# A change to a kernel

A Trainium2 kernel in raw Bass. Each change is traced through the code before it is run; then its result is given, and at the end why.

## The inputs

From the reference program:

~~~python
D_MODEL = 1024
BATCH = 1
SEQ = 256
DEPTH = 1
DEC_BATCH = 8
DEC_SEQ = 1
PAST_LEN = 2048
PAGE_SIZE = 128
N_BRANCH = 4
BR_WIDTH = D_MODEL // 2
N_GROUPS = 4
GROUP_CH = BR_WIDTH // N_GROUPS
CHUNK = 128
CONV_B_WIDTH = 3
POOL_WINDOWS = (2, 4, 8, 16)
POOL_STATE = max(POOL_WINDOWS) - 1
CONF_WIDTH = 31
N_EXPERTS = 64
TOP_K = 8
N_EXPERT_GROUPS = 8
TOPK_GROUPS = 4
D_EXPERT = D_MODEL // 4
D_SHARED = D_EXPERT
ROUTED_SCALE = 2.5
EPS = 1e-6
A_COLS = 2 * BR_WIDTH
B_COLS = 3 * BR_WIDTH
C_COLS = BR_WIDTH
D_COLS = 2 * BR_WIDTH
G_COLS = N_BRANCH * D_MODEL
IN_COLS = A_COLS + B_COLS + C_COLS + D_COLS + G_COLS
IN_SPLITS = (A_COLS, A_COLS + B_COLS, A_COLS + B_COLS + C_COLS, A_COLS + B_COLS + C_COLS + D_COLS)
kernel_name = "hybrid_gated_conv_pool_chunkmlp_moe_decoder_step"
~~~

The reference program's inputs, by name, type and shape:

~~~text
x_prompt: float32 [1, 256, 1024]
x_sample: float32 [8, 1, 1024]
state_conv: float32 [1, 8, 2, 512]
state_pool: float32 [1, 8, 15, 512]
state_conf: float32 [1, 8, 30, 512]
c_prompt: float32 [1, 1024]
c_sample: float32 [8, 1024]
ada_w: float32 [1, 1024, 6144]
ada_b: float32 [1, 6144]
norm1_g: float32 [1, 1024]
norm2_g: float32 [1, 1024]
w_in: float32 [1, 1024, 8192]
sgu_ln_g: float32 [1, 512]
sgu_ln_b: float32 [1, 512]
sgu_w: float32 [1, 4, 128, 128]
sgu_b: float32 [1, 4, 128]
conv_w: float32 [1, 3, 512]
pool_w: float32 [1, 4, 128, 128]
pool_scale: float32 [1, 512]
conf_w: float32 [1, 31, 512]
conf_b: float32 [1, 512]
conf_ln_g: float32 [1, 512]
conf_ln_b: float32 [1, 512]
w_branch: float32 [1, 4, 512, 1024]
w_out: float32 [1, 1024, 1024]
router_w: float32 [1, 1024, 64]
router_bias: float32 [1, 64]
e_gate: float32 [1, 64, 1024, 256]
e_up: float32 [1, 64, 1024, 256]
e_down: float32 [1, 64, 256, 1024]
s_gate: float32 [1, 1024, 256]
s_up: float32 [1, 1024, 256]
s_down: float32 [1, 256, 1024]
final_g: float32 [1024]
~~~

## The kernel

This version passes the check below. Parts that the changes do not touch are left out, as marked.

~~~python
from contextlib import ExitStack
import numpy as np
import concourse.bass as bass
from concourse import mybir
F32 = mybir.dt.float32
F32R = mybir.dt.float32r
I32 = mybir.dt.int32
ALU = mybir.AluOpType
ACT = mybir.ActivationFunctionType
AX = mybir.AxisListType
P = 128
D = 1024
KT = D // P
# ... lines 14 to 16 left out
NS = 8
TOK = SEQ + NS
TILES = [(0, P), (P, P), (2 * P, NS)]
NC_ROWS = NS + 1
HC, HP, HF = 2, 15, 30
NE = 64
NG = 8
TOPG = 4
FE = D // 4
EPS = 1e-6
ROUTED_SCALE = 2.5
BLK = 512
UNIT = BLK // 2
RING = 4
NBANK = 8
# ... lines 32 to 102 left out
        return "z", j, 2 * h + q
    return "zg", (j - 8) // 2, 4 * (j % 2) + 2 * h + q
BIG = 4096.0
CAP = P
# ... lines 107 to 112 stand in the diff
                      conv_w, pool_w, pool_scale, conf_w, conf_b, conf_ln_g, conf_ln_b,
                      w_branch, w_out, router_w, router_bias, e_gate, e_up, e_down,
                      s_gate, s_up, s_down, final_g,
                      y_prompt, y_sample, conv_p, pool_p, conf_p, conv_s, pool_s, conf_s, chunk_v_s,
                      h_table, y_even, y_odd):
    with ExitStack() as ctx:
        def sb(name, shape, dt=F32):
            return ctx.enter_context(nc.sbuf_tensor(name, shape, dt))
        twins = {}
        def sb_twin(name, shape):
            t = sb(name, shape)
            at = nc.sbuf_base - 4 * int(np.prod(shape[1:]))
            twins[name] = nc.alloc_sbuf_tensor_at(name + "_r", shape, F32R, offset=at)
            return t
        def as_r(ap):
            return bass.AP(tensor=twins[ap.tensor.name], offset=ap.offset, ap=ap.ap)
        def sem(name):
            return ctx.enter_context(nc.semaphore(name))
        psum = ctx.enter_context(nc.psum_tensor("psum", [P, NBANK, 512], F32))
# ... lines 132 to 151 left out
        confH = take(CT * NS * HF).rearrange("p (c s h) -> p c s h", c=CT, h=HF)
        x_sb = sb("x_sb", [P, 3, D])
        xn = sb_twin("xn", [P, 3, D])
        hT = sb_twin("hT", [P, KT, TOK])
# ... lines 156 to 162 stand in the diff
        sgub = mid[:, 3616:4128].rearrange("p (g q) -> p g q", g=CT)
# ... lines 164 to 171 stand in the diff
        rtb = sb("rtb", [P, NE])
        cT = sb("cT", [P, KT, NC_ROWS])
        prm = sb("prm", [P, CT, NPROW])
        S1 = sb("S1", [P, KT, NC_ROWS])
# ... lines 176 to 209 left out
        hTf = hT[:, :, :].rearrange("p k t -> p (k t)")
# ... lines 211 to 213 left out
        st_conf, st_conv, st_pool = st_rows[:, 0, :], st_rows[:, 1, :], bc[:, 1, 0:BR]
        y_rows = mT[:, :, :].rearrange("p k t -> p (k t)")[:, 0:2 * D].rearrange("p (b d) -> p b d", b=2)
        xg = [xn[:, 0, :], xn[:, 1, :], xn[:, 2, :], bc[:, 2, :]]
# ... lines 217 to 219 left out
        stat = xnf[:, 0:2 * TOK].rearrange("p (a t) -> p a t", a=2)
        hT_hi = xnf[:, 784:784 + KT * TOK].rearrange("p (k t) -> p k t", k=KT)
        y_hi = early[:, AT_CGP:AT_CGP + CT * TOK].rearrange("p (c t) -> p c t", c=CT)
        m_hi = sg
# ... lines 224 to 248 stand in the diff
        scattered = [sem(f"scattered{b}") for b in range(2)]
        gu_full = [sem(f"gu_full{s}") for s in range(UNROLL)]
        down_full = [sem(f"down_full{s}") for s in range(UNROLL)]
        def col(c, r, n=P):
            return prm[0:n, c, r:r + 1]
        def await_full(eng, name):
            b, before = bank_of(name)
            eng.wait_ge(bank_full[b], before + 1)
            return psum[:, b, :]
        def free(ins, name):
            return ins.then_inc(bank_free[bank_of(name)[0]], 1)
        def await_freed(eng, name):
            b, before = bank_of(name)
            eng.wait_ge(bank_free[b], before + 1)
        def need(eng, sem_, value):
            if not isinstance(value, int) or value > 0:
                eng.wait_ge(sem_, value)
# ... lines 266 to 282 left out
            n = KT * UNIT // 2
            return high_room(u)[:, q * n:(q + 1) * n].rearrange("p (k n) -> p k n", k=CT if u[0] == "br" else KT)
        def await_unit(eng, u):
            i = UNIT_AT[u]
# ... lines 287 to 292 stand in the diff
        fin_y = wexp[:, 0:1, :].rearrange("p s n -> p (s n)").rearrange("p (t a d) -> p t a d", t=3, a=2)
        def extra_passes(eng, step):
            eng.wait_ge(S["cnt_ready"], 1)
            longest = eng.value_load(cnt_i[0:1, 0:1], min_val=0, max_val=TOK)
            with eng.If(longest > CAP):
                for r in range(1, ROUNDS):
                    with eng.Fori(0, NE) as e:
                        step(r, e, NE * (r - 1) + e)
        block = ctx.enter_context(nc.Block())
        @block.sync
        def _(sp):
            for i, u in enumerate(UNITS):
                if i >= RING:
                    await_full(sp, last_job(UNITS[i - RING], 1))
                sp.dma_start(unit_view(u), unit_source(*u)).then_inc(ring_full[i % RING], 16)
                if u == ("ada", 5, 1):
                    await_full(sp, "modT")
                    sp.dma_start(mod[:, :], ada_b[0:1, 2 * D:].to_broadcast([NC_ROWS, 4 * D])).then_inc(S["ld_mod2"], 16)
            sp.wait_ge(S["consts"], 2)
            for table in (y_even, y_odd):
                for t0, p, a in ((0, P, 2), (SEQ, NS, 1)):
                    sp.dma_start(table[t0:t0 + p * a].rearrange("(p a) (b c) -> p (a b) c", p=p, c=P),
                                 zeros[0:p, :].unsqueeze(1).to_broadcast([p, a * KT, P])).then_inc(S["tables_zero"], 16)
            await_full(sp, ("mix", MIX_ORDER[-1], 1))
            sp.dma_start(wexp[:, 1, 0:2048], s_gate[0].rearrange("(p k) f -> p (k f)", k=KT)).then_inc(S["sh_load"], 16)
            sp.dma_start(wexp[:, 1, 2048:4096], s_up[0].rearrange("(p k) f -> p (k f)", k=KT)).then_inc(S["sh_load"], 16)
            sp.dma_start(wexp[:, 1, 4096:6144], s_down[0].rearrange("(p j) n -> p (j n)", j=2)).then_inc(S["sh_load"], 16)
            def load_expert(e, s):
                sp.dma_start(wexp[:, s, 0:2048], gate_v[e]).then_inc(gu_full[s], 16)
                sp.dma_start(wexp[:, s, 2048:4096], up_v[e]).then_inc(gu_full[s], 16)
                sp.dma_start(wexp[:, s, 4096:6144], down_v[e]).then_inc(down_full[s], 16)
            load_expert(0, 0)
            load_expert(2, 2)
            load_expert(3, 3)
            await_full(sp, ("sy", 2, 1))
# ... lines 328 to 334 stand in the diff
                        sp.dma_start(wexp[:, s, base:base + n], view[bass.ds(UNROLL * i + s, 1)].rearrange("e p n -> (e p) n")).then_inc(f, 16)
            def extra(r, e, n):
# ... lines 337 to 343 stand in the diff
                for a, table in enumerate((y_even, y_odd)):
                    sp.dma_start(fin_y[0:n, t, a], table[t0:t0 + n]).then_inc(fin_ld[t], 16)
            for t, (t0, n) in enumerate(TILES):
                sp.wait_ge(S["fin_ready"], t + 1)
                dst = y_sample[:, 0, :] if t == 2 else y_prompt[0, t0:t0 + n, :]
                sp.dma_start(dst, x_sb[0:n, t, :]).then_inc(S["out_done"], 16)
            sp.wait_ge(S["out_done"], 3 * 16)
        @block.gpsimd
        def _(pool):
            n_chain = [0]
            def link(ins):
                n_chain[0] += 1
                ins.then_inc(S["pool_chain"], 1)
                pool.wait_ge(S["pool_chain"], n_chain[0])
# ... lines 358 to 367 left out
            g.affine_select(out=ident[:], in_=ident[:], compare_op=ALU.not_equal, fill=1.0, base=0,
                            pattern=[[-1, P]], channel_multiplier=1).then_inc(S["consts"], 1)
# ... lines 370 to 385 left out
            g.memset(sc[:], 0.0).then_inc(S["consts"], 1)
# ... lines 387 to 393 left out
            for c, u in enumerate(SPLIT):
                for q in range(2):
                    pool.wait_ge(S["w_hi"], 2 * c + q + 1)
                    g.tensor_tensor(out=as_r(low(u, q)), in0=low(u, q), in1=as_r(high(u, q)).bitcast(F32),
                                    op=ALU.subtract).then_inc(S["w_lo"], 1)
            for m, t in enumerate(MIX_ORDER):
                t0, n = TILES[t]
                pool.wait_ge(S["h2_ready"], m + 1)
                g.dma_start(h_table[t0:t0 + n], xn[0:n, t, :]).then_inc(S["h2_stored"], 16)
            pool.wait_ge(S["x2_ready"], 6)
            g.dma_start(fing, final_g.rearrange("(a d) -> a d", a=1).to_broadcast([P, D])).then_inc(S["ld_fin"], 16)
            pool.wait_ge(S["h2_stored"], 3 * 16)
            pool.wait_ge(S["tables_zero"], 4 * 16)
# ... lines 407 to 416 left out
            def scatter(i, j):
                e = UNROLL * i + j
                pool.wait_ge(S["scatter_row_ready"], e + 1)
                need(pool, scattered[j % 2], 16 * (2 * i + j // 2))
                pool.wait_ge(S["ys_act"], e + 1)
                pool.wait_ge(S["ys_dve"], e + 1)
                pool.sem_inc(S["dma_may_go"], 1)
# ... lines 424 to 435 stand in the diff
            body(0, first=True)
# ... lines 437 to 442 stand in the diff
            def extra(r, e, n):
                pool.wait_ge(S["x_idx"], n + 1)
                pool.sem_inc(S["dma_may_go"], 1)
                g.indirect_dma_start(out=xg[0], out_offset=None, in_=h_table,
                                     in_offset=bass.IndirectOffsetOnAxis(ap=idx[:, 0, 0:1].bitcast(mybir.dt.uint32), axis=0),
                                     bounds_check=last_token, oob_is_err=False).then_inc(S["x_gat"], 16)
                pool.wait_ge(S["x_y"], n + 1)
                pool.sem_inc(S["dma_may_go"], 1)
                g.indirect_dma_start(out=y_even, out_offset=bass.IndirectOffsetOnAxis(ap=idx[:, 0, 0:1].bitcast(mybir.dt.uint32), axis=0),
                                     in_=y_rows[:, 0, :], in_offset=None,
                                     bounds_check=last_token, oob_is_err=False, compute_op=ALU.add).then_inc(S["x_sc"], 16)
                pool.wait_ge(S["x_sc"], 16 * n + 16)
            extra_passes(pool, extra)
            pool.sem_inc(S["moe_done"], 1)
            for t in (1, 2):
                n = TILES[t][1]
                pool.wait_ge(fin_ld[t], 2 * 16)
                g.tensor_tensor(out=fin_y[0:n, t, 0], in0=fin_y[0:n, t, 0], in1=fin_y[0:n, t, 1], op=ALU.add).then_inc(S["fin_sum"], 1)
            pool.wait_ge(S["states_done"], 3 * 16)
            pool.wait_ge(S["v_stored"], 16)
            pool.wait_ge(S["st_stored"], 6 * 16)
        @block.tensor
        def _(pe):
            mm = nc.tensor.matmul
# ... lines 467 to 479 left out
            def mm3(out, a, b, start, stop):
                for x, y in ((0, 0), (0, 1), (1, 0)):
                    last = mm(out, a[x], b[y], start=start and x == y == 0, stop=stop and x == 1)
                return last
# ... lines 484 to 608 left out
            def turn_h(t):
                t0, n = TILES[t]
# ... lines 611 to 616 left out
            for m, t in enumerate(MIX_ORDER):
                t0, n = TILES[t]
# ... lines 619 to 636 left out
            pe.wait_ge(S["sh_load"], 48)
# ... lines 638 to 643 left out
            pe.wait_ge(S["sel_ready"], 1)
# ... lines 645 to 652 left out
            def token_list(i, j):
                e = UNROLL * i + j
                pe.wait_ge(S["oh_ready"], e + 1)
# ... lines 656 to 660 left out
                last.then_inc(S["list_done"], 1)
            claim("lists")
            token_list(0, 0)
            await_freed(pe, ("shared_up", 1))
            for m, (t, h) in enumerate([(t, h) for t in range(3) for h in range(2)]):
                t0, n = TILES[t]
                out = claim(("sy", t, h))
                for f in range(2):
                    last = mm(out[0:n, :], sh_actT[:, f, t0:t0 + n], w_dn[1][:, f, h * BLK:(h + 1) * BLK], start=(f == 0), stop=(f == 1))
                full(last, ("sy", t, h))
                if m < UNROLL - 1:
                    token_list(0, m + 1)
            for name in JOBS[-6:] + ["slot"]:
                await_freed(pe, name)
# ... lines 675 to 696 stand in the diff
                need(pe, S["actT_ready"], e)
                for h in range(2):
                    last = turn(psum[:, 2, h * P:(h + 1) * P], act[:, j % 2, h:FE:2], P)
                last.then_inc(S["tact_done"], 1)
# ... lines 701 to 722 stand in the diff
                        down(pi, pj)
                    if not last:
                        token_list(i + 1, j)
            turn_rows(0, 0)
            body(0, first=True)
            with pe.Fori(1, NE // UNROLL - 1) as i:
                body(i)
            body(NE // UNROLL - 1, last=True)
            turn_act(NE // UNROLL - 1, UNROLL - 1)
            down(NE // UNROLL - 1, UNROLL - 1)
            def extra(r, e, n):
                pe.wait_ge(S["x_oh"], n + 1)
                for t in range(3):
                    rhs = tab[:, t, :, :].rearrange("p e c -> p (e c)")[:, bass.ds(2 * e, 2)]
                    last = mm(psum[:, LIST_BANK, 0:2], oh[:, 0, t, :], rhs, start=(t == 0), stop=(t == 2))
                last.then_inc(S["x_list"], 1)
                pe.wait_ge(S["x_gat"], 16 * n + 16)
                for k in range(KT):
                    last = turn(psum[:, 5 + k // 4, (k % 4) * P:(k % 4 + 1) * P], xg[0][:, k:D:KT], P)
                last.then_inc(S["x_xt"], 1)
# ... lines 743 to 749 stand in the diff
                    last = turn(psum[:, 2, h * P:(h + 1) * P], act[:, 0, h:FE:2], P)
                last.then_inc(S["x_tact"], 1)
# ... lines 752 to 758 stand in the diff
        def _(ac):
            n_chain = [0]
            def link(ins):
                n_chain[0] += 1
                ins.then_inc(S["act_chain"], 1)
                ac.wait_ge(S["act_chain"], n_chain[0])
            def load(dst, src, name):
                ac.dma_start(dst, src).then_inc(S[name], 16)
            F = nc.scalar.activation
# ... lines 768 to 791 left out
            ac.wait_ge(S["ld_c"], 32)
            F(crow[:, :], crow[:, :], ACT.Silu).then_inc(S["c_silu"], 1)
            def row_norm(src_sem, value, done):
# ... lines 795 to 798 left out
                F(st[:, :, 1], st[:, :, 0], ACT.Sqrt, scale=1.0 / D, bias=epsc[:, 0:1]).then_inc(done, 1)
            ac.wait_ge(S["consts"], 2)
# ... lines 801 to 870 left out
            def split_y(n, k):
# ... lines 872 to 879 left out
                F(as_r(y_hi), ybr[:, k], ACT.Copy).then_inc(S["y_hi_ready"], 1)
            for n, k in enumerate(BR_ORDER):
                if k == 0:
                    await_freed(ac, "cmean")
                    F(tmpT[:, :, :], dcv[:, :, :], ACT.Square).then_inc(S["sq_ready"], 1)
                if k == 3:
                    b = await_full(ac, "cvar")
                    free(F(stat[:, 0, :], b[:, 0:TOK], ACT.Sqrt, bias=epsc[:, 0:1]), "cvar")
                    ac.wait_ge(S["dn_ready"], 1)
                    for c in range(CT):
                        F(ybr[:, 3, c, :], dcv[:, c, :], ACT.Silu, scale=col(c, R_CLNG), bias=col(c, R_CLNB)).then_inc(S["yd_ready"], 1)
                split_y(n, k)
                for d in range(KT):
                    while_pe_on("win", 8 + 2 * k + d // 4, d // 2 % 2, d % 2)
                    b = await_full(ac, ("zg", k, d))
                    if n:
                        await_freed(ac, ("pr", BR_ORDER[n - 1], d))
# ... lines 897 to 900 left out
            for half in range(2):
                for d in range(4 * half, 4 * half + 4):
                    ac.wait_ge(S["mrg_ready"], d + 1)
                    F(as_r(m_hi[:, d, :]), mT[:, d, :], ACT.Copy).then_inc(S["m_hi_ready"], 1)
                split_until(2 * SPLIT_AT["out", 1, half] + 2)
            def h2_out(t):
                t0, n = TILES[t]
                for h in range(2):
                    b = await_full(ac, ("h2T", t, h))
                    free(F(hT[:, 4 * h:4 * h + 4, t0:t0 + n], b[:, 0:4 * n].rearrange("p (k c) -> p k c", k=4), ACT.Copy), ("h2T", t, h))
            for m, t in enumerate(MIX_ORDER):
                t0, n = TILES[t]
                ac.wait_ge(S["x2_ready"], 2 * m + 2)
                link(F(xn[0:n, t, :], x_sb[0:n, t, :], ACT.Square, accum_out=st[0:n, t, 0:1]))
                F(st[0:n, t, 1:2], st[0:n, t, 0:1], ACT.Sqrt, scale=1.0 / D, bias=epsc[0:n, 0:1]).then_inc(S["x2_sq"], 1)
# ... lines 916 to 918 left out
            b = await_full(ac, "logit")
            for t, (t0, n) in enumerate(TILES):
                last = F(sc[0:n, t, :], b[0:n, t * NE:(t + 1) * NE], ACT.Sigmoid)
            free(last, "logit")
# ... lines 923 to 973 stand in the diff
                link(F(xn[0:n, t, :], x_sb[0:n, t, :], ACT.Square, accum_out=st[0:n, t, 0:1]))
                F(st[0:n, t, 1:2], st[0:n, t, 0:1], ACT.Sqrt, scale=1.0 / D, bias=epsc[0:n, 0:1]).then_inc(S["fin_sq"], 1)
        @block.vector
        def _(ve):
            n_chain = [0]
            V = nc.vector
            def mark(ins):
                n_chain[0] += 1
                ins.then_inc(S["dve_chain"], 1)
                return n_chain[0]
            def link(ins):
                ve.wait_ge(S["dve_chain"], mark(ins))
            ve.wait_ge(S["consts"], 2)
# ... lines 987 to 992 left out
            ve.wait_ge(S["x_sq"], 1)
            link(V.reciprocal(st[:, :, 2], st[:, :, 1]))
            for t, (t0, n) in enumerate(TILES):
                V.tensor_scalar(xn[0:n, t, :], x_sb[0:n, t, :], st[0:n, t, 2:3], None, ALU.mult).then_inc(S["x_norm"], 1)
            b = await_full(ve, "cT")
            free(V.tensor_copy(cT[:].rearrange("p k r -> p (k r)"), b[:, 0:KT * NC_ROWS]), "cT")
            b = await_full(ve, "prow0")
            free(V.tensor_copy(prm[:].rearrange("p c r -> p (c r)"), b[:, 0:CT * NPROW]), "prow0")
            b = await_full(ve, "wsT")
            free(V.tensor_copy(wsT.rearrange("p g q -> p (g q)"), b[:, :]), "wsT")
            ve.wait_ge(S["ld_param"], NPARAM * 16)
            for c in range(CT):
                last = V.tensor_scalar(wdiag[:, c, :], ident[0:NS, 0:NS], w00[:, c:c + 1], None, ALU.mult)
            last.then_inc(S["ws_ready"], 1)
            for n, (dst, rows) in enumerate(((convH.rearrange("p c s h -> p c (s h)"), NS * HC),
# ... lines 1008 to 1010 left out
                b = await_full(ve, ("hist", n))
                free(V.tensor_copy(dst, b[:, 0:CT * rows].rearrange("p (c r) -> p c r", c=CT)), ("hist", n))
            def ada_out(j):
                for h in range(2):
                    b = await_full(ve, ("ada", j, h))
# ... lines 1016 to 1033 left out
                V.tensor_tensor(hT[:, k, SEQ:TOK], hT[:, k, SEQ:TOK], S1[:, k, 0:NS], ALU.add).then_inc(S["h_ready"], 1)
            for k in range(KT):
                ve.wait_ge(S["h_hi"], k + 1)
                V.tensor_tensor(as_r(hT[:, k, :]), hT[:, k, :], as_r(hT_hi[:, k, :]).bitcast(F32), ALU.subtract).then_inc(S["h_split"], 1)
# ... lines 1038 to 1091 left out
                V.scalar_tensor_tensor(ybr[:, 2, c, SEQ:], part, 1.0 / win, new, ALU.mult, ALU.subtract).then_inc(S["pooled_ready"], 1)
# ... lines 1093 to 1102 left out
                V.tensor_tensor(ybr[:, 0, c, :], ybr[:, 0, c, :], tmpT[:, c, :], ALU.mult).then_inc(S["ya_ready"], 1)
# ... lines 1104 to 1122 left out
                    V.scalar_tensor_tensor(mod[:, 2 * D:3 * D], mod[:, 2 * D:3 * D], 1.0, bc[0:NC_ROWS, 2, :], ALU.add, ALU.mult).then_inc(S["g2_rows"], 1)
# ... lines 1124 to 1131 left out
            for n, k in enumerate(BR_ORDER):
# ... lines 1133 to 1139 left out
                    V.tensor_tensor(dcv[:, :, :], dcv[:, :, :], stat[:, 1:2, :].to_broadcast([P, CT, TOK]), ALU.mult).then_inc(S["dn_ready"], 1)
                ve.wait_ge(S["y_hi_ready"], n + 1)
                V.tensor_tensor(as_r(ybr[:, k]), ybr[:, k], as_r(y_hi).bitcast(F32), ALU.subtract).then_inc(S["y_split"], 1)
                for d in range(KT):
# ... lines 1144 to 1147 left out
                    else:
                        free(V.tensor_tensor(sg[:, d, :], b[:, 0:TOK], sg[:, d, :], ALU.mult), ("pr", k, d))
                        await_freed(ve, ("pr", k, d))
                        ins = V.tensor_tensor(mT[:, d, :], mT[:, d, :], sg[:, d, :], ALU.add)
# ... lines 1152 to 1159 left out
                V.tensor_tensor(as_r(mT[:, d, :]), mT[:, d, :], as_r(m_hi[:, d, :]).bitcast(F32), ALU.subtract).then_inc(S["m_split"], 1)
            def rows_of(i, t, n, a, b):
                return mod[0:n, i * D + a:i * D + b] if t == 2 else bc[0:n, i, a:b]
            await_freed(ve, ("bc", 0, 1))
            await_freed(ve, ("bc", 2, 1))
            for m, t in enumerate(MIX_ORDER):
                t0, n = TILES[t]
# ... lines 1167 to 1205 left out
            V.tensor_tensor(sel[:], sel[:], valid[:].unsqueeze(2).to_broadcast([P, 3, NE]), ALU.mult).then_inc(S["sel_ready"], 1)
            ve.wait_ge(S["sel_ready"], 1)
# ... lines 1208 to 1213 left out
            b = await_full(ve, "slot")
# ... lines 1215 to 1217 left out
            await_freed(ve, "slot")
            V.tensor_copy(cnt_i[:], cnt_f[:]).then_inc(S["cnt_ready"], 1)
            def one_hot(i, j):
# ... lines 1221 to 1225 left out
                last.then_inc(S["oh_ready"], 1)
            def list_out(i, j):
                e = UNROLL * i + j
                ve.wait_ge(S["list_done"], e + 1)
                need(ve, S["scatter_row_ready"], e - 3)
                need(ve, S["act_ready"], e - 3)
                V.tensor_scalar(idx[:, j, :], psum[:, LIST_BANK, 0:1], BIG, None, ALU.add)
                V.tensor_copy(gcol[:, j, :], psum[:, LIST_BANK, 1:2]).then_inc(S["lst_ready"], 1)
            def keep_scatter_row(i, j):
                e = UNROLL * i + j
# ... lines 1236 to 1246 stand in the diff
                need(ve, S["tact_done"], e - 1)
                V.scalar_tensor_tensor(act[:, j % 2, :], psum[:, j % 2, FE:2 * FE], gcol[:, j, :], silu[:, j % 2, :],
# ... lines 1249 to 1292 stand in the diff
                    last = V.tensor_scalar(oh[:, 0, t, :], iota_f[:], posm[:, t, bass.ds(e, 1)], float(-CAP * r), ALU.subtract, ALU.is_equal)
                last.then_inc(S["x_oh"], 1)
                ve.wait_ge(S["x_list"], n + 1)
# ... lines 1296 to 1302 stand in the diff
                V.tensor_copy(y_rows[:, 0, :].rearrange("p (b n) -> p b n", b=2), psum[:, 3:5, :]).then_inc(S["x_y"], 1)
                ve.wait_ge(S["x_sc"], 16 * n + 16)
            extra_passes(ve, extra)
            for t, (t0, n) in enumerate(TILES):
                if t == 0:
                    ve.wait_ge(fin_ld[t], 2 * 16)
                    link(V.tensor_tensor(fin_y[0:n, t, 0], fin_y[0:n, t, 0], fin_y[0:n, t, 1], ALU.add))
                else:
                    ve.wait_ge(S["fin_sum"], t)
                link(V.tensor_tensor(fin_y[0:n, t, 0], fin_y[0:n, t, 0], rows_of(3, t, n, 0, D), ALU.mult))
                V.tensor_tensor(x_sb[0:n, t, :], x_sb[0:n, t, :], fin_y[0:n, t, 0], ALU.add).then_inc(S["fin_red"], 1)
            ve.wait_ge(S["ld_fin"], 16)
            for t, (t0, n) in enumerate(TILES):
                ve.wait_ge(S["fin_sq"], t + 1)
                link(V.reciprocal(st[0:n, t, 2:3], st[0:n, t, 1:2]))
                V.scalar_tensor_tensor(x_sb[0:n, t, :], x_sb[0:n, t, :], st[0:n, t, 2:3], fing[0:n, :], ALU.mult, ALU.mult).then_inc(S["fin_ready"], 1)
# ... lines 1319 to 1342 left out
~~~

## The check

Each version is built for the chip and then run in the instruction-level simulator with its race detector on. The run must end, and the outputs must be finite and agree with the reference within bounds. A version can fail by a data race, a semaphore race, a deadlock, NaN or inf, wrong values, a read of memory that it has not written, or a refusal by the build. The simulator fills memory that was never written with NaN and refuses most reads of bytes that still belong to an earlier tile.

## Change 1, to the kernel above

~~~diff
--- before.py
+++ after.py
@@ -107,6 +107,7 @@
 ROUNDS = -(-TOK // CAP)
 UNROLL = 4
 NPARAM = 8
+PIECE = 2 * 2 * FE
 SLOTF = 2 * KT * FE + 2 * D
 def bass_decoder_step(nc, x_prompt, x_sample, state_conv, state_pool, state_conf, c_prompt, c_sample,
                       ada_w, ada_b, norm1_g, norm2_g, w_in, sgu_ln_g, sgu_ln_b, sgu_w, sgu_b,
@@ -156,7 +157,7 @@
         mod = sb("mod", [NC_ROWS, 4 * D])
         bc = sb("bc", [P, 4, D])
         mT = sb_twin("mT", [P, KT, TOK])
-        mid = sb("mid", [P, 5 * D + 64])
+        mid = sb_twin("mid", [P, 5 * D + 64])
         dcv = mid[:, 0:CT * TOK].rearrange("p (c t) -> p c t", c=CT)
         v_sb = mid[:, 1056:2592].rearrange("p (t c) -> p t c", t=3)
         lnv = mid[:, 2592:3616].rearrange("p (a c) -> p a c", a=2)
@@ -164,8 +165,9 @@
         poolw = mid[:, 4128:4640].rearrange("p (g q) -> p g q", g=CT)
         wsT = mid[:, 4640:5152].rearrange("p (g q) -> p g q", g=CT)
         crow = mid[0:NC_ROWS, 0:D]
-        shared = mid[:, 0:3 * D].rearrange("p (t d) -> p t d", t=3)
-        xgT = mid[:, 3 * D:5 * D].rearrange("p (b k c) -> p b k c", b=2, k=KT)
+        piece_rooms = [mid[:, n * PIECE:(n + 1) * PIECE] for n in range(3)]
+        xgT_hi = mid[:, 3 * D:4 * D].rearrange("p (k c) -> p k c", k=KT)
+        xgT_lo = mid[:, 4 * D:5 * D].rearrange("p (k c) -> p k c", k=KT)
         w00 = sb("w00", [NS, CT])
         wdiag = sb("wdiag", [NS, CT, NS])
         rtw = sb("rtw", [P, KT, NE])
@@ -224,25 +226,27 @@
         spare_hi = [early[:, AT_GLUP:AT_GLUP + KT * UNIT], early[:, AT_YBR1:AT_YBR1 + KT * UNIT]]
         silu = hTf[:, 0:512].rearrange("p (b f) -> p b f", b=2)
         act = hTf[:, 512:1024].rearrange("p (b f) -> p b f", b=2)
-        actT = hTf[:, 1024:1536].rearrange("p (b j c) -> p b j c", b=2, j=2)
+        actT_hi = hTf[:, 1024:1536].rearrange("p (b j c) -> p b j c", b=2, j=2)
+        actT_lo = hTf[:, 1536:2048].rearrange("p (b j c) -> p b j c", b=2, j=2)
         mTf = mT[:, :, :].rearrange("p k t -> p (k t)")
         sh_silu = mTf[:, 0:2 * TOK].rearrange("p (j t) -> p j t", j=2)
         sh_actT = mTf[:, 2 * TOK:4 * TOK].rearrange("p (j t) -> p j t", j=2)
+        sh_part = mTf[:, 1056:1056 + BLK]
         fing = bc[:, 0, :]
         oh = bc[:, 1, 0:6 * P].rearrange("p (b t c) -> p b t c", b=2, t=3)
         bank_full = [sem(f"bank_full{b}") for b in range(NBANK)]
         bank_free = [sem(f"bank_free{b}") for b in range(NBANK)]
         ring_full = [sem(f"ring_full{s}") for s in range(RING)]
-        names = """cnt_ready ld_mod2 consts tables_zero sh_load dn_done x_xt x_w moe_done
+        names = """cnt_ready ld_mod2 consts tables_zero sh_load down_done x_xt x_w moe_done
                    fin_ready out_done pool_chain ld_stage wg_masked states_done w_hi w_lo h2_ready
                    h2_stored x2_ready ld_fin lst_ready xt_done dma_may_go scatter_row_ready ys_act ys_dve
-                   x_idx x_gat x_y x_sc fin_sum v_stored st_stored c_silu x_norm
-                   h_split v_ready ws_ready ld_param pooled_ready g2_rows dconv_ready sq_ready y_split
-                   m_split sel_ready oh_ready list_done xgt_act xgt_dve act_ready gu_done actT_ready
-                   tact_done x_oh x_list x_xgt x_gu x_act x_tact x_actT x_dn
-                   act_chain ld_c ld_x x_sq h_ready h_hi v_mean v_std ya_ready
-                   y_hi_ready dn_ready yd_ready mrg_ready m_hi_ready x2_sq silu_ready x_silu fin_red
-                   fin_sq dve_chain ld_mod sg_used""".split()
+                   down_hi down_lo x_idx x_gat x_y x_sc fin_sum v_stored st_stored
+                   c_silu x_norm h_split v_ready ws_ready ld_param pooled_ready g2_rows dconv_ready
+                   sq_ready y_split m_split sel_ready oh_ready list_done xgt_lo act_ready up_lo
+                   up_done actT_ready tact_done x_oh x_list x_xgt x_gu x_act x_tact
+                   x_actT x_dn act_chain ld_c ld_x x_sq h_ready h_hi v_mean
+                   v_std ya_ready y_hi_ready dn_ready yd_ready mrg_ready m_hi_ready x2_sq up_hi
+                   xgt_hi actT_hi_ready silu_ready x_silu fin_red fin_sq dve_chain ld_mod sg_used""".split()
         S = {n: sem(n) for n in names}
         fin_ld = [sem(f"fin_ld{t}") for t in range(3)]
         gathered = [sem(f"gathered{b}") for b in range(UNROLL)]
@@ -287,6 +291,16 @@
             eng.wait_ge(ring_full[i % RING], 16 * (i // RING + 1))
         w_gu = [wexp[:, s, 0:4096].rearrange("p (a k f) -> p k a f", a=2, k=KT) for s in range(UNROLL)]
         w_dn = [wexp[:, s, 4096:6144].rearrange("p (j n) -> p j n", j=2) for s in range(UNROLL)]
+        def piece(j, n):
+            return w_gu[j][:, 2 * n:2 * n + 2] if n < 4 else w_dn[j][:, :, (n - 4) * BLK:(n - 3) * BLK]
+        def piece_hi(e_is, n):
+            if n < 4:
+                room = piece_rooms[(n if e_is == "first" else n + 1) % 3]
+                return room.rearrange("p (k a f) -> p k a f", k=2, a=2)
+            room = piece_rooms[(n - 3 if e_is == "last" else n + 1) % 3]
+            return room.rearrange("p (j n) -> p j n", j=2)
+        def place(e):
+            return "first" if isinstance(e, int) and e == 0 else "last" if isinstance(e, int) and e == NE - 1 else None
         gate_v = e_gate[0].rearrange("e (p k) f -> e p (k f)", k=KT)
         up_v = e_up[0].rearrange("e (p k) f -> e p (k f)", k=KT)
         down_v = e_down[0].rearrange("e (p j) n -> e p (j n)", j=2)
@@ -328,7 +342,7 @@
             load_expert(1, 1)
             with sp.Fori(1, NE // UNROLL) as i:
                 for s in range(UNROLL):
-                    sp.wait_ge(S["dn_done"], UNROLL * i + (s - 3))
+                    sp.wait_ge(S["down_done"], 2 * UNROLL * i + 2 * (s - 3))
                     for w, base, f, n in ((e_gate, 0, gu_full[s], 2048), (e_up, 2048, gu_full[s], 2048),
                                           (e_down, 4096, down_full[s], 2048)):
                         view = {0: gate_v, 2048: up_v, 4096: down_v}[base]
@@ -337,7 +351,7 @@
                 sp.wait_ge(S["x_xt"], n + 1)
                 for at, view in ((0, gate_v), (2048, up_v), (4096, down_v)):
                     sp.dma_start(wexp[:, 0, at:at + 2048], view[bass.ds(e, 1)].rearrange("e p n -> (e p) n")).then_inc(S["x_w"], 16)
-            sp.wait_ge(S["dn_done"], NE)
+            sp.wait_ge(S["down_done"], 2 * NE)
             extra_passes(sp, extra)
             sp.wait_ge(S["moe_done"], 1)
             for t, (t0, n) in enumerate(TILES):
@@ -424,12 +438,19 @@
                 g.indirect_dma_start(out=(y_even, y_odd)[j % 2], out_offset=bass.IndirectOffsetOnAxis(ap=scatter_row[:, j, :].bitcast(mybir.dt.uint32), axis=0),
                                      in_=y_rows[:, j % 2, :], in_offset=None,
                                      bounds_check=last_token, oob_is_err=False, compute_op=ALU.add).then_inc(scattered[j % 2], 16)
+            def down_low(i, j):
+                e = UNROLL * i + j
+                for f in range(2):
+                    hi, lo = piece_hi(place(e), 4 + f), piece(j, 4 + f)
+                    pool.wait_ge(S["down_hi"], 2 * e + f + 1)
+                    g.tensor_tensor(out=as_r(lo), in0=lo, in1=as_r(hi).bitcast(F32), op=ALU.subtract).then_inc(S["down_lo"], 1)
             await_full(pool, ("h2T", MIX_ORDER[-1], 1))
             for j in range(UNROLL):
                 gather(0, j)
             def body(i, first=False, last=False):
                 for j in range(UNROLL):
                     if not (first and j == 0):
+                        down_low(i if j else i - 1, (j - 1) % UNROLL)
                         scatter(i if j else i - 1, (j - 1) % UNROLL)
                     if not last:
                         gather(i + 1, j)
@@ -437,6 +458,7 @@
             with pool.Fori(1, NE // UNROLL - 1) as i:
                 body(i)
             body(NE // UNROLL - 1, last=True)
+            down_low(NE // UNROLL - 1, UNROLL - 1)
             scatter(NE // UNROLL - 1, UNROLL - 1)
             pool.wait_ge(scattered[0], 16 * (NE // 2))
             pool.wait_ge(scattered[1], 16 * (NE // 2))
@@ -675,22 +697,23 @@
             def turn_rows(i, j):
                 e = UNROLL * i + j
                 pe.wait_ge(gathered[j], 16 * (i + 1))
-                need(pe, S["xgt_act"], e)
-                need(pe, S["xgt_dve"], e)
+                need(pe, S["xgt_lo"], e)
                 for k in range(KT):
                     last = turn(psum[:, 5 + k // 4, (k % 4) * P:(k % 4 + 1) * P], xg[j][:, k:D:KT], P)
                 last.then_inc(S["xt_done"], 1)
-            def up(i, j, ks):
-                e = UNROLL * i + j
-                if ks[0] == 0:
-                    pe.wait_ge(gu_full[j], 32 * (i + 1))
-                    pe.wait_ge(S["xgt_act"], e + 1)
-                    pe.wait_ge(S["xgt_dve"], e + 1)
+            def up(i, j, pieces):
+                e = UNROLL * i + j
+                if pieces[0] == 0:
+                    pe.wait_ge(S["xgt_lo"], e + 1)
                     need(pe, S["act_ready"], e - 1)
-                for k in ks:
-                    last = mm(psum[:, j % 2, :], xgT[:, j % 2, k, :], w_gu[j][:, k], start=(k == 0), stop=(k == KT - 1))
-                if ks[-1] == KT - 1:
-                    last.then_inc(S["gu_done"], 1)
+                for n in pieces:
+                    pe.wait_ge(S["up_lo"], 4 * e + n + 1)
+                    hi, lo = as_r(piece_hi(place(e), n)), as_r(piece(j, n))
+                    for kk in range(2):
+                        k = 2 * n + kk
+                        last = mm3(psum[:, j % 2, :].rearrange("p (a f) -> p a f", a=2), [as_r(xgT_hi[:, k, :]), as_r(xgT_lo[:, k, :])],
+                                   [hi[:, kk], lo[:, kk]], start=(k == 0), stop=(k == KT - 1))
+                    last.then_inc(S["up_done"], 1)
             def turn_act(i, j):
                 e = UNROLL * i + j
                 pe.wait_ge(S["act_ready"], e + 1)
@@ -701,22 +724,22 @@
             def down(i, j):
                 e = UNROLL * i + j
                 pe.wait_ge(S["actT_ready"], e + 1)
-                pe.wait_ge(down_full[j], 16 * (i + 1))
-                need(pe, S["ys_act"], e)
-                need(pe, S["ys_dve"], e)
                 for h in range(2):
+                    pe.wait_ge(S["down_lo"], 2 * e + h + 1)
+                    need(pe, S["ys_dve" if h else "ys_act"], e)
+                    hi, lo = as_r(piece_hi(place(e), 4 + h)), as_r(piece(j, 4 + h))
                     for f in range(2):
-                        last = mm(psum[:, 3 + h, :], actT[:, j % 2, f, :], w_dn[j][:, f, h * BLK:(h + 1) * BLK],
-                                  start=(f == 0), stop=(f == 1))
-                last.then_inc(S["dn_done"], 1)
+                        last = mm3(psum[:, 3 + h, :], [as_r(actT_hi[:, j % 2, f, :]), as_r(actT_lo[:, j % 2, f, :])],
+                                   [hi[:, f, :], lo[:, f, :]], start=(f == 0), stop=(f == 1))
+                    last.then_inc(S["down_done"], 1)
             def body(i, first=False, last=False):
                 for j in range(UNROLL):
                     prev = not (first and j == 0)
                     pi, pj = (i if j else i - 1), (j - 1) % UNROLL
-                    up(i, j, range(0, 4))
+                    up(i, j, (0, 1))
                     if prev:
                         turn_act(pi, pj)
-                    up(i, j, range(4, KT))
+                    up(i, j, (2, 3))
                     if not (last and j == UNROLL - 1):
                         turn_rows(i if j < 3 else i + 1, (j + 1) % UNROLL)
                     if prev:
@@ -743,7 +766,7 @@
                 pe.wait_ge(S["x_xgt"], n + 1)
                 pe.wait_ge(S["x_w"], 48 * n + 48)
                 for k in range(KT):
-                    last = mm(psum[:, 0, :], xgT[:, 0, k, :], w_gu[0][:, k], start=(k == 0), stop=(k == KT - 1))
+                    last = mm(psum[:, 0, :], xgT_hi[:, k, :], w_gu[0][:, k], start=(k == 0), stop=(k == KT - 1))
                 last.then_inc(S["x_gu"], 1)
                 pe.wait_ge(S["x_act"], n + 1)
                 for h in range(2):
@@ -752,7 +775,7 @@
                 pe.wait_ge(S["x_actT"], n + 1)
                 for h in range(2):
                     for f in range(2):
-                        last = mm(psum[:, 3 + h, :], actT[:, 0, f, :], w_dn[0][:, f, h * BLK:(h + 1) * BLK], start=(f == 0), stop=(f == 1))
+                        last = mm(psum[:, 3 + h, :], actT_hi[:, 0, f, :], w_dn[0][:, f, h * BLK:(h + 1) * BLK], start=(f == 0), stop=(f == 1))
                 last.then_inc(S["x_dn"], 1)
             extra_passes(pe, extra)
         @block.scalar
@@ -923,51 +946,79 @@
             for j in range(2):
                 b = await_full(ac, ("shared_gate", j))
                 free(F(sh_silu[:, j, :], b[:, 0:TOK], ACT.Silu), ("shared_gate", j))
-            for t, (t0, n) in enumerate(TILES):
-                for h in range(2):
-                    b = await_full(ac, ("sy", t, h))
-                    free(F(shared[0:n, t, h * BLK:(h + 1) * BLK], b[0:n, :], ACT.Copy), ("sy", t, h))
-            def rows_out(i, j):
+            def up_high(i, j, n):
+                e = UNROLL * i + j
+                if n == 0:
+                    ac.wait_ge(gu_full[j], 32 * (i + 1))
+                if n in (0, 3):
+                    need(ac, S["up_done"], 4 * e + n // 3)
+                else:
+                    need(ac, S["down_done"], 2 * e + n - 4)
+                F(as_r(piece_hi(place(e), n)), piece(j, n), ACT.Copy).then_inc(S["up_hi"], 1)
+            def down_high(i, j, f):
+                e = UNROLL * i + j
+                if f == 0:
+                    ac.wait_ge(down_full[j], 16 * (i + 1))
+                if place(e) != "last":
+                    ac.wait_ge(S["up_done"], 4 * e + 6 + f)
+                elif f == 0:
+                    ac.wait_ge(S["up_done"], 4 * e + 4)
+                else:
+                    ac.wait_ge(S["down_done"], 2 * e - 1)
+                F(as_r(piece_hi(place(e), 4 + f)), piece(j, 4 + f), ACT.Copy).then_inc(S["down_hi"], 1)
+            def rows_high(i, j):
                 e = UNROLL * i + j
                 ac.wait_ge(S["xt_done"], e + 1)
-                need(ac, S["gu_done"], e - 1)
-                F(xgT[:, j % 2, 0:4, :], psum[:, 5, :].rearrange("p (k c) -> p k c", k=4), ACT.Copy).then_inc(S["xgt_act"], 1)
-            def act_turned(i, j):
+                need(ac, S["up_done"], 4 * e)
+                F(as_r(xgT_hi), psum[:, 5:7, :].rearrange("p b (k c) -> p (b k) c", k=4), ACT.Copy).then_inc(S["xgt_hi"], 1)
+            def act_high(i, j):
                 e = UNROLL * i + j
                 ac.wait_ge(S["tact_done"], e + 1)
-                need(ac, S["dn_done"], e - 1)
-                F(actT[:, j % 2], psum[:, 2, 0:2 * P].rearrange("p (h c) -> p h c", h=2), ACT.Copy).then_inc(S["actT_ready"], 1)
+                need(ac, S["down_done"], 2 * e - 2)
+                F(as_r(actT_hi[:, j % 2]), psum[:, 2, 0:2 * P].rearrange("p (h c) -> p h c", h=2), ACT.Copy).then_inc(S["actT_hi_ready"], 1)
             def y_out(i, j):
                 e = UNROLL * i + j
-                ac.wait_ge(S["dn_done"], e + 1)
+                ac.wait_ge(S["down_done"], 2 * e + 1)
                 need(ac, scattered[j % 2], 16 * (2 * i + j // 2))
                 F(y_rows[:, j % 2, 0:BLK], psum[:, 3, :], ACT.Copy).then_inc(S["ys_act"], 1)
             def body(i, first=False, last=False):
                 for j in range(UNROLL):
                     prev = not (first and j == 0)
+                    more = not (last and j == UNROLL - 1)
                     pi, pj = (i if j else i - 1), (j - 1) % UNROLL
+                    ni, nj = (i if j < 3 else i + 1), (j + 1) % UNROLL
                     e = UNROLL * i + j
+                    up_high(i, j, 3)
                     if prev:
-                        act_turned(pi, pj)
-                    ac.wait_ge(S["gu_done"], e + 1)
+                        down_high(pi, pj, 0)
+                        act_high(pi, pj)
+                        down_high(pi, pj, 1)
+                    ac.wait_ge(S["up_done"], 4 * e + 4)
                     need(ac, S["act_ready"], e - 1)
                     F(silu[:, j % 2, :], psum[:, j % 2, 0:FE], ACT.Silu).then_inc(S["silu_ready"], 1)
-                    if not (last and j == UNROLL - 1):
-                        rows_out(i if j < 3 else i + 1, (j + 1) % UNROLL)
+                    if more:
+                        up_high(ni, nj, 0)
+                        rows_high(ni, nj)
+                        up_high(ni, nj, 1)
+                        up_high(ni, nj, 2)
                     if prev:
                         y_out(pi, pj)
-            rows_out(0, 0)
+            for n in range(3):
+                up_high(0, 0, n)
+            rows_high(0, 0)
             body(0, first=True)
             with ac.Fori(1, NE // UNROLL - 1) as i:
                 body(i)
             body(NE // UNROLL - 1, last=True)
-            act_turned(NE // UNROLL - 1, UNROLL - 1)
+            down_high(NE // UNROLL - 1, UNROLL - 1, 0)
+            act_high(NE // UNROLL - 1, UNROLL - 1)
+            down_high(NE // UNROLL - 1, UNROLL - 1, 1)
             y_out(NE // UNROLL - 1, UNROLL - 1)
             def extra(r, e, n):
                 ac.wait_ge(S["x_gu"], n + 1)
                 F(silu[:, 0, :], psum[:, 0, 0:FE], ACT.Silu).then_inc(S["x_silu"], 1)
                 ac.wait_ge(S["x_tact"], n + 1)
-                F(actT[:, 0], psum[:, 2, 0:2 * P].rearrange("p (h c) -> p h c", h=2), ACT.Copy).then_inc(S["x_actT"], 1)
+                F(actT_hi[:, 0], psum[:, 2, 0:2 * P].rearrange("p (h c) -> p h c", h=2), ACT.Copy).then_inc(S["x_actT"], 1)
             extra_passes(ac, extra)
             for t, (t0, n) in enumerate(TILES):
                 ac.wait_ge(S["fin_red"], t + 1)
@@ -1236,11 +1287,21 @@
                 ve.wait_ge(S["lst_ready"], e + 1)
                 need(ve, scattered[j % 2], 16 * (2 * i + j // 2 - 1))
                 V.tensor_copy(scatter_row[:, j, :], idx[:, j, :]).then_inc(S["scatter_row_ready"], 1)
-            def rows_out(i, j):
-                e = UNROLL * i + j
-                ve.wait_ge(S["xt_done"], e + 1)
-                need(ve, S["gu_done"], e - 1)
-                V.tensor_copy(xgT[:, j % 2, 4:8, :], psum[:, 6, :].rearrange("p (k c) -> p k c", k=4)).then_inc(S["xgt_dve"], 1)
+            def up_low(i, j, n):
+                e = UNROLL * i + j
+                hi, lo = piece_hi(place(e), n), piece(j, n)
+                ve.wait_ge(S["up_hi"], 4 * e + n + 1)
+                V.tensor_tensor(as_r(lo), lo, as_r(hi).bitcast(F32), ALU.subtract).then_inc(S["up_lo"], 1)
+            def rows_low(i, j):
+                e = UNROLL * i + j
+                ve.wait_ge(S["xgt_hi"], e + 1)
+                V.tensor_tensor(as_r(xgT_lo), psum[:, 5:7, :].rearrange("p b (k c) -> p (b k) c", k=4), as_r(xgT_hi).bitcast(F32),
+                                ALU.subtract).then_inc(S["xgt_lo"], 1)
+            def act_low(i, j):
+                e = UNROLL * i + j
+                ve.wait_ge(S["actT_hi_ready"], e + 1)
+                V.tensor_tensor(as_r(actT_lo[:, j % 2]), psum[:, 2, 0:2 * P].rearrange("p (h c) -> p h c", h=2),
+                                as_r(actT_hi[:, j % 2]).bitcast(F32), ALU.subtract).then_inc(S["actT_ready"], 1)
             def gated(i, j):
                 e = UNROLL * i + j
                 ve.wait_ge(S["silu_ready"], e + 1)
@@ -1249,44 +1310,59 @@
                                        ALU.mult, ALU.mult).then_inc(S["act_ready"], 1)
             def y_out(i, j):
                 e = UNROLL * i + j
-                ve.wait_ge(S["dn_done"], e + 1)
+                ve.wait_ge(S["down_done"], 2 * e + 2)
                 need(ve, scattered[j % 2], 16 * (2 * i + j // 2))
                 V.tensor_copy(y_rows[:, j % 2, BLK:2 * BLK], psum[:, 4, :]).then_inc(S["ys_dve"], 1)
             def body(i, first=False, last=False):
                 for j in range(UNROLL):
                     prev = not (first and j == 0)
                     pi, pj = (i if j else i - 1), (j - 1) % UNROLL
+                    ni, nj = (i if j < 3 else i + 1), (j + 1) % UNROLL
+                    up_low(i, j, 2)
                     if not last:
                         one_hot(i + 1, j)
+                    up_low(i, j, 3)
+                    if prev:
+                        act_low(pi, pj)
                     keep_scatter_row(i, j)
                     gated(i, j)
                     if not (last and j == UNROLL - 1):
-                        rows_out(i if j < 3 else i + 1, (j + 1) % UNROLL)
+                        up_low(ni, nj, 0)
+                        rows_low(ni, nj)
+                        up_low(ni, nj, 1)
                     if prev:
                         y_out(pi, pj)
                     if not last:
                         list_out(i + 1, j)
-                    if first and j < 3:
-                        t, n = j, TILES[j][1]
-                        await_freed(ve, ("sy", t, 1))
-                        await_freed(ve, ("bc", 3, 1))
-                        link(V.tensor_tensor(shared[0:n, t, :], shared[0:n, t, :], rows_of(3, t, n, 0, D), ALU.mult))
-                        V.tensor_tensor(x_sb[0:n, t, :], x_sb[0:n, t, :], shared[0:n, t, :], ALU.add)
+            def take_shared(t, h):
+                n = TILES[t][1]
+                a = slice(h * BLK, (h + 1) * BLK)
+                b = await_full(ve, ("sy", t, h))
+                free(V.tensor_tensor(sh_part[0:n, :], b[0:n, :], rows_of(3, t, n, a.start, a.stop), ALU.mult), ("sy", t, h))
+                await_freed(ve, ("sy", t, h))
+                link(V.tensor_tensor(x_sb[0:n, t, a], x_sb[0:n, t, a], sh_part[0:n, :], ALU.add))
             one_hot(0, 0)
             for j in range(2):
                 b = await_full(ve, ("shared_up", j))
                 await_freed(ve, ("shared_gate", j))
                 free(V.tensor_tensor(sh_actT[:, j, :], b[:, 0:TOK], sh_silu[:, j, :], ALU.mult), ("shared_up", j))
             one_hot(0, 1)
+            await_freed(ve, ("bc", 3, 1))
             for j in range(UNROLL):
                 list_out(0, j)
                 if j < 2:
                     one_hot(0, j + 2)
-            rows_out(0, 0)
+                take_shared(j // 2, j % 2)
+            take_shared(2, 0)
+            take_shared(2, 1)
+            up_low(0, 0, 0)
+            rows_low(0, 0)
+            up_low(0, 0, 1)
             body(0, first=True)
             with ve.Fori(1, NE // UNROLL - 1) as i:
                 body(i)
             body(NE // UNROLL - 1, last=True)
+            act_low(NE // UNROLL - 1, UNROLL - 1)
             y_out(NE // UNROLL - 1, UNROLL - 1)
             def extra(r, e, n):
                 for t in range(3):
@@ -1296,7 +1372,7 @@
                 V.tensor_scalar(idx[:, 0, :], psum[:, LIST_BANK, 0:1], BIG, None, ALU.add)
                 V.tensor_copy(gcol[:, 0, :], psum[:, LIST_BANK, 1:2]).then_inc(S["x_idx"], 1)
                 ve.wait_ge(S["x_xt"], n + 1)
-                V.tensor_copy(xgT[:, 0, :, :], psum[:, 5:7, :].rearrange("p b (k c) -> p (b k) c", k=4)).then_inc(S["x_xgt"], 1)
+                V.tensor_copy(xgT_hi[:, :, :], psum[:, 5:7, :].rearrange("p b (k c) -> p (b k) c", k=4)).then_inc(S["x_xgt"], 1)
                 ve.wait_ge(S["x_silu"], n + 1)
                 V.scalar_tensor_tensor(act[:, 0, :], psum[:, 0, FE:2 * FE], gcol[:, 0, :], silu[:, 0, :], ALU.mult, ALU.mult).then_inc(S["x_act"], 1)
                 ve.wait_ge(S["x_dn"], n + 1)
~~~

### Trace

1. The hunks, in order.
 - Constants: `PIECE = 2 * 2 * FE` = 1024.
 - `mid` becomes `sb_twin`. `shared` and `xgT` go. Three `piece_rooms` take `mid` 0:3072, `xgT_hi` 3072:4096, `xgT_lo` 4096:5120.
 - `actT` splits into `actT_hi` (hTf 1024:1536) and `actT_lo` (1536:2048). `sh_part` is mTf 1056:1568. `dn_done`, `gu_done`, `xgt_act`, `xgt_dve` go; nine names come.
 - New helpers `piece`, `piece_hi`, `place`.
 - Sync: slot reuse and the tail wait on `down_done`, two per expert.
 - GpSimd: `down_low` before each `scatter`.
 - TensorE: `up` and `down` use `mm3` on hi/lo pieces; the extra passes use the hi buffers as plain F32.
 - ScalarE: `up_high`, `down_high`, `rows_high`, `act_high`; the `sy` copies go.
 - VectorE: `up_low`, `rows_low`, `act_low`, `take_shared`; extra pass writes `xgT_hi`.

2. Space and twins. `mid` is 5184 floats = 20736 bytes, a multiple of 128, so the twin's `nc.sbuf_base - 4 * ...` lands on it provided the base sits right after it, as for the other twins. No bytes are added. hTf has 8*264 = 2112 columns, so 1536:2048 fits; `sh_part` ends at 1568 < 2112. `as_r(piece(...))` needs `wexp` or its parent in `twins`; that declaration is left out. The semaphore count grows by five.

3. Shapes. `w_gu[j][:, 2n:2n+2]` is [128,2,2,256], and the room view "p (k a f)" with k=2, a=2 agrees (1024). `hi[:, kk]` is [128,2,256], the output `psum[:, j % 2, :]` viewed as (2,256): 512 columns, one bank. Down pieces are [128,2,512] against "(j n)". All matmul operands in these loops are F32R by `as_r`, each written under that name by ScalarE, VectorE or GpSimd. `mm3` starts on the first product and stops on x=1. `rows_low` and `act_low` take one PSUM input and one SBUF input. GpSimd's operands are SBUF only, as the Trainium skill's PSUM page requires.

4. Do the three rooms rotate without clash? Expert 0 uses rooms 0,1,2,0 for its up pieces. Others use up 1,2,0,1; down uses 2,0. ScalarE order is up3(e), down0(e-1), down1(e-1), up0..2(e+1): rooms 1,2,0,1,2,0. From e=0: 0,1,2,0, then up0..2(1) at 1,2,0. For e=63, "last" puts down pieces in 1,2 after down(62) in 2,0. The cycle is unbroken; each room's previous holder is three pieces back. The register loop reaches e=59 and prepares 60, both `None`, and integer calls give the same.

5. Do the waits cover that holder? up0(e): up3(e-1), value 4e; wait `4 * e + n // 3` = 4e. up1: down0(e-2), value 2e-3; wait `2 * e + n - 4` = 2e-3. up2: down1(e-2), 2e-2, equal. up3: up0(e), 4e+1, equal. down0(e): up1(e+1), 4e+6, equal; down1: up2(e+1), 4e+7, equal. Last: down0(63) follows up3(63), 4e+4; down1 follows down0(62), 125 = 2e-1. At e=1, up1 and up2 skip their waits (-1, 0), but their rooms held up2(0) and up3(0), and ScalarE has already waited `up_done` 4. The matmuls wait on `up_lo`/`down_lo`, so a done count also covers the subtracting engine's read.

6. Other buffers. `rows_high(e)` needs `up_done` 4e, so the single `xgT_hi/lo` is free. `turn_rows(e)` needs `xgt_lo` e, and VectorE waits `xgt_hi` before reading banks 5 and 6, so ScalarE and VectorE never read a bank together there. Bank 2: `turn_act(e)` needs `actT_ready` e, raised after both reads. `act_high` needs `down_done` 2e-2, so slot j%2 of expert e-2 is spent. Banks 0/1: `act_ready` e-1. Banks 3 and 4 are gated separately by `ys_act` and `ys_dve`; `y_out` reads bank 3 at 2e+1 while TensorE writes bank 4.

7. Slot reload: `2 * UNROLL * i + 2 * (s - 3)`; i=1, s=0 gives 2, expert 0 finished. i=15, s=3 gives 120, expert 59. Before that point every gate, up and down piece was read, since the second down half follows all of them. `gu_full` is awaited at n=0 by ScalarE, `down_full` at f=0; the dropped TensorE waits follow through hi and lo.

8. Can the engines lock? A middle trip, expert e with e-1 pending. ScalarE up3(e) needs TensorE's piece 0; VectorE supplied lows 0 and 1 the trip before. TensorE then does `turn_act(e-1)`, needing the earlier `gated`. ScalarE down0 needs piece 1, `act_high` needs `tact_done`, down1 needs piece 2, whose low is VectorE's first act this trip. Piece 3 comes from up3. Silu, up0(e+1), `rows_high` follow `turn_rows(e+1)`. Then TensorE `down(e-1)` needs `act_low` (before `gated`) and GpSimd's lows, which GpSimd takes first in its trip. up1 and up2(e+1) wait for that down's halves. `scatter` then waits for `y_out`, which comes after up2. No edge points back.

9. First trip. ScalarE issues up0..2(0), then `rows_high(0)` after TensorE's `turn_rows(0,0)`; VectorE lows 0 and 1; then `up_high(0,0,3)` needs `up_done` 1, supplied. Last: after `body(15)`, down0(63), `act_high`, down1, with `act_low`, `down_low`, `turn_act`, `down` each called once more. Lows 2 and 3 of expert 63 lie in the body. Closed.

10. `take_shared`. TensorE runs list 0, sy(0,0), list 1, sy(0,1), list 2, sy(1,0), list 3 and the rest. VectorE interleaves `list_out(0,j)`, `one_hot(0,j+2)` and one take; each list_out needs only lists and one-hots ahead of it. TensorE waits for the last six jobs freed, and six takes free them. `sh_part`: `await_freed` orders write before add, and `link` orders add before the next overwrite. `y_rows` overlaps `sh_part` at 1024:1536, but its write follows VectorE's first `up_low`, after all takes. `await_freed(ve, ("bc", 3, 1))` covers the gate rows.

11. ScalarE now writes `mid` 0:3072 sooner, after the shared-gate Silu. Could old readers of `dcv` or `v_sb` be live? ScalarE has passed `x2_ready`, and the TensorE banks full after it, so the compute of the branches is behind. A `v_stored` transfer may read `v_sb`; its issue and any earlier wait are left out. The removed `shared` writes already covered those bytes, but later, so this stays a small open risk.

12. Extra passes: `xgT_hi`, `actT_hi` and `wexp` slot 0 are written as F32 and read as F32, under the existing x_ semaphores; sync starts them after `down_done` 128. The split keeps hi*hi, hi*lo and lo*hi, so the lost term is tiny.

13. No fault is met in the printed lines. The riskiest new access is ScalarE overwriting a room while TensorE may still read it; `need(ac, S["down_done"], 2 * e + n - 4)` and its sisters cover the room's last holder. What remains open is the unprinted `wexp` twin and the early `v_sb` store. The forecast is a pass.

Verdict before the run: it passes the check (chance of passing: 80 in 100).

### Result

The version passed the check.

## Why change 1 passed

A near version deadlocked:

~~~text
DeadlockException: Deadlock detected!
simulate(): machine quiescent with 23 timeline(s) still parked — deadlock:
  core 0 I-3917: parked on SemWait { wait: SyncWait { sync_type: semaphore, id: 171, ant_name: Some("xgt_lo"), wait_mode: sem_ge_imm, wait_value: Some(1), wait_reg: None }, receive_overhead_ns: 12 }
  core 0 I-5519: parked on SemWait { wait: SyncWait { sync_type: semaphore, id: 174, ant_name: Some("up_done"), wait_mode: sem_ge_imm, wait_value: Some(1), wait_reg: None }, receive_overhead_ns: 8 }
[cut]
~~~

From that version to this one:

~~~diff
--- before.py
+++ after.py
@@ -952,5 +952,5 @@
                     ac.wait_ge(gu_full[j], 32 * (i + 1))
                 if n in (0, 3):
-                    need(ac, S["up_done"], 4 * e + (n + 1) % 4)
+                    need(ac, S["up_done"], 4 * e + n // 3)
                 else:
                     need(ac, S["down_done"], 2 * e + n - 4)
~~~

The place most easily broken is the reuse wait in `up_high`. ScalarE is first to act on each piece: `up_low` waits for `up_hi`, and TensorE's `up` waits for `up_lo`, so a wait on `up_done` may name only pieces already obtainable.

The room rotation fixes the counts. From expert 2 on, up0(e) takes the room of up3(e-1), finished at 4e; up0(1) takes that of up1(0), finished at 2, and its wait of 4 covers it. up3(e) takes the room of up0(e), finished at 4e+1. `4 * e + n // 3` gives exactly 4e and 4e+1. For expert 0, n=0 gives 0, which `need` skips.

The near version's `4 * e + (n + 1) % 4` swaps these. At e=0, n=0 it asks for 1 before any product exists. The message shows I-5519 parked on `up_done` with value 1, likely that ScalarE wait. Behind it in ScalarE's program is `rows_high(0, 0)`, so `xgt_hi` never rises and `rows_low` gives no `xgt_lo`. I-3917 is parked on `xgt_lo` value 1, likely TensorE's `up(0, 0)`. The cycle closes.

The swap would also leave up3 waiting for only 4e. The rule comes from the code: wait at least for the room's last holder, and for no piece that cannot yet be finished.

On a chip. No chip run of this version is shown, and a pass in the simulator leaves that open.

The trace in hindsight. Step 5 decided it, with step 9 for the start; the reuse counts recompute correctly. Step 8 is false at "Silu, up0(e+1), `rows_high` follow `turn_rows(e+1)`": only `rows_high` waits for `xt_done`; Silu needs `up_done` 4e+4 and `act_ready`, up0(e+1) needs `gu_full` and `up_done` 4e+4. Step 10 is false at "overlaps sh_part at 1024:1536": `y_rows` spans mTf 0:2048, so the overlap is all of 1056:1568. Step 5 is false at e=1 for "up0(e): up3(e-1)": expert 0 put up3 in room 0, so up0(1) in room 1 follows up1(0), finished at 2, and the wait of 4 is more than enough. None of these changes the outcome. Step 2 left the `wexp` twin open and step 11 the `v_sb` store, both on left-out lines; the pass settles them for the checker.

To carry over. When staging buffers rotate across pieces, work out each buffer's last holder and compare the wait value with it exactly, first at expert 0, where the producer must start without waiting for its own consumer.
